# A change to a kernel

A Trainium2 kernel in Tile. Each change is traced through the code before it is run; then its result is given, and at the end why.

## The inputs

From the reference program:

~~~python
D_MODEL = 1024
BATCH = 1
SEQ = 256
DEPTH = 1
GRID_W = 64
CTX_LEN = 256
HGRN_HEADS = 4
HGRN_DK = 128
HGRN_DV = 128
HGRN_W = HGRN_HEADS * HGRN_DK
GLA_HEADS = 4
GLA_DK = 64
GLA_DV = 128
GLA_WK = GLA_HEADS * GLA_DK
GLA_WV = GLA_HEADS * GLA_DV
GLA_GATE_RANK = 16
GLA_GATE_NORMALIZER = 16.0
CHUNK = 64
IN_SIZES = (HGRN_W, HGRN_W, HGRN_W, HGRN_W, HGRN_W,
            GLA_WK, GLA_WK, GLA_WV, GLA_GATE_RANK, GLA_GATE_RANK, GLA_WV,
            D_MODEL, D_MODEL)
IN_DIM = sum(IN_SIZES)
N_EXPERTS = 32
TOP_K = 4
D_EXPERT = 1024
SWIGLU_LIMIT = 7.0
SWIGLU_ALPHA = 1.702
MOE_BLOCK = 256
NORM_EPS = 1e-6
kernel_name = "hybrid_hgrn2_gla_moe_prefix_dit"
_drawn_inputs = setup_inputs
def setup_inputs(seed: int = 0) -> dict:
    key = jax.random.key(seed)
    ks = jax.random.split(key, 27)
    nrm = lambda k, shape, s: jax.random.normal(k, shape, jnp.float32) * s
    gain = lambda k, shape: 1.0 + 0.02 * jax.random.normal(k, shape, jnp.float32)
    D, E, F = D_MODEL, N_EXPERTS, D_EXPERT
    return {
        "x": nrm(ks[0], (BATCH, SEQ, D), 1.0),
        "c": nrm(ks[1], (BATCH, D), 1.0),
        "ctx": nrm(ks[2], (BATCH, CTX_LEN, D), 1.0),
        "c_ctx": nrm(ks[3], (D,), 1.0),
        "w_ada": nrm(ks[4], (DEPTH, D, 6 * D), 0.5 * D ** -0.5),
        "b_ada": nrm(ks[5], (DEPTH, 6 * D), 0.01),
        "g_pre_mix": gain(ks[6], (DEPTH, D)),
        "g_post_mix": gain(ks[7], (DEPTH, D)),
        "g_pre_ffn": gain(ks[8], (DEPTH, D)),
        "g_post_ffn": gain(ks[9], (DEPTH, D)),
        "w_in": nrm(ks[10], (DEPTH, D, IN_DIM), D ** -0.5),
        "hgrn_lb": nrm(ks[11], (DEPTH + 1, 2, HGRN_W), 0.1),
        "hgrn_norm_w": gain(ks[12], (DEPTH, HGRN_DV)),
        "gla_gk_w2": nrm(ks[13], (DEPTH, 2, GLA_GATE_RANK, GLA_WK), GLA_GATE_RANK ** -0.5),
        "gla_gk_b": nrm(ks[14], (DEPTH, 2, GLA_WK), 0.1),
        "gla_norm_w": gain(ks[15], (DEPTH, GLA_DV)),
        "w_up_a": nrm(ks[16], (DEPTH, HGRN_W, D), HGRN_W ** -0.5),
        "w_up_b": nrm(ks[17], (DEPTH, GLA_WV, D), GLA_WV ** -0.5),
        "w_o": nrm(ks[18], (DEPTH, D, D), D ** -0.5),
        "w_router": nrm(ks[19], (DEPTH, D, E), D ** -0.5),
        "b_router": nrm(ks[20], (DEPTH, E), 0.01),
        "w_gate": nrm(ks[21], (DEPTH, E, D, F), D ** -0.5),
        "b_gate": nrm(ks[22], (DEPTH, E, F), 0.01),
        "w_up": nrm(ks[23], (DEPTH, E, D, F), D ** -0.5),
        "b_up": nrm(ks[24], (DEPTH, E, F), 0.01),
        "w_down": nrm(ks[25], (DEPTH, E, F, D), F ** -0.5),
        "b_down": nrm(ks[26], (DEPTH, E, D), 0.01),
    }
def setup_inputs(seed=0):
    import zlib
    import numpy as np
    out = dict(_drawn_inputs(seed))
    spreads = {}
    factors = {'g_post_mix': 4.354,
     'g_post_ffn': 8.0,
     'hgrn_norm_w': 7.767,
     'gla_norm_w': 4.674,
     'b_router': 2.9,
     'b_gate': 8.0,
     'b_up': 8.0,
     'b_down': 8.0}
    for name, (base, spread) in spreads.items():
        noise = np.random.default_rng([zlib.crc32(name.encode()), seed]).standard_normal(out[name].shape)
        drawn = base * np.exp(spread * noise) if base else spread * noise
        out[name] = __import__('jax').numpy.asarray(drawn.astype(out[name].dtype))
    for name, factor in factors.items():
        out[name] = (out[name] * factor).astype(out[name].dtype)
    return out
~~~

## The kernel

This version passes the check below. Parts that the changes do not touch are left out, as marked.

~~~python
from contextlib import ExitStack
import concourse.bass as bass
import concourse.tile as tile
from concourse import mybir
from concourse.masks import make_identity
from concourse._compat import with_exitstack
F32 = mybir.dt.float32
F32R = mybir.dt.float32r
I32 = mybir.dt.int32
BF16 = mybir.dt.bfloat16
U32 = mybir.dt.uint32
AF = mybir.ActivationFunctionType
ALU = mybir.AluOpType
AX = mybir.AxisListType
ENG = mybir.EngineType
PSUM = bass.MemoryType.PSUM
P = 128
D = 1024
KT = D // P
L = 256
T = 512
NB = T // P
EPS = 1e-6
NE = 32
SLOTS = 64
NG = 2
UNIT = 2048
URGENT = 2000
RING_A = 4
RING_B = 8
RING_C = 5
C_ZB, C_IA, C_OGA, C_QB, C_VB, C_R, C_OGB, C_MGA, C_MGB = (
# ... lines 33 to 42 left out
):
# ... lines 44 to 47 left out
    def mm(o, a, b, start, stop):
        nc.tensor.matmul(o, lhsT=a, rhs=b, start=start, stop=stop, skip_group_check=True)
    def mm3(o, a, b, start, stop):
        mm(o, a[0], b[0], start, False)
        mm(o, a[0], b[1], False, False)
        mm(o, a[1], b[0], False, stop)
    def tr(o, i, n=P):
        nc.tensor.transpose(o, i, ident[:n, :n])
    const = ctx.enter_context(tc.tile_pool(name="const", bufs=1, side="left"))
    rings = [ctx.enter_context(tc.tile_pool(name="ring_a", bufs=RING_A, side="left"))]
    slots = [0] * RING_A
    scan_ctx = ExitStack()
    scan = scan_ctx.enter_context(tc.tile_pool(name="scan", bufs=1, side="left"))
    mix_ctx, mid_ctx = ExitStack(), ExitStack()
    mix = mix_ctx.enter_context(tc.tile_pool(name="mix", bufs=1, side="right"))
    mid = mid_ctx.enter_context(tc.tile_pool(name="mid", bufs=1, side="right"))
    ps_ctx = ExitStack()
    pb = ps_ctx.enter_context(tc.tile_pool(name="pb", bufs=3, space=PSUM))
    px = ps_ctx.enter_context(tc.tile_pool(name="px", bufs=2, space=PSUM))
    psc = ps_ctx.enter_context(tc.tile_pool(name="psc", bufs=1, space=PSUM))
# ... lines 68 to 71 left out
    def cols(key, w, c0, n=256):
# ... lines 73 to 75 left out
    def load_more():
        while at["load"] < min(at["done"] + len(slots), len(stream)):
            key, src = stream[at["load"]]
            pool = rings[slots[at["turn"] % len(slots)]]
            at["turn"] += 1
            t = pool.tile([P, UNIT], F32, name="wt")
# ... lines 82 to 85 left out
    def grow(name, n):
        rings.append(ctx.enter_context(tc.tile_pool(name=name, bufs=n, side="left", reuse_waits="tile")))
        slots[:] = [len(rings) - 1] * n + slots[at["turn"] % len(slots):] + slots[:at["turn"] % len(slots)]
        at["turn"] = 0
    def take(key, hold=False):
        assert stream[at["take"]][0] == key, (stream[at["take"]][0], key)
        if not hold:
            at["done"] = at["take"]
        load_more()
        at["take"] += 1
        return loaded.pop(key)
    def both(name, w, c0):
        for h in range(2):
            cols(f"{name}{h}", w, c0 + 256 * h)
    def ada_col(j, h):
        cols(f"ada{j}{h}", w_ada[0], 512 * j + 256 * h)
    later = [(j, h) for j in (6, 7, 8, 9, 4, 5, 10, 11) for h in range(2)]
    spread = {}
    def unit(name, h, w, c0, ada=0):
        cols(f"{name}{h}", w, c0 + 256 * h)
        spread[f"{name}{h}"] = [later.pop(0) for _ in range(min(ada, len(later)))]
        for j, i in spread[f"{name}{h}"]:
            ada_col(j, i)
    for i in range(4):
        ada_col(i // 2, i % 2)
        ada_col(2 + i // 2, i % 2)
# ... lines 112 to 126 stand in the diff
    for h in range(4):
        cols(f"wo{h}", w_o[0], 256 * h)
    def expert_units(nm, e):
        w = {"g": w_gate, "u": w_up, "d": w_down}[nm]
        for k in range(4):
            rows_(f"{nm}{e}{k}", w[0, e], 2 * k, 2)
# ... lines 133 to 141 stand in the diff
    for dst, src in ((x_sb, x), (ctx_sb, ctx_tok)):
        for t in range(2):
            nc.sync.dma_start(dst[:, t], src[0, t * P:(t + 1) * P, :])
    rows = scan.tile([116, P], F32, name="rows")
    for r0, src in ((84, c), (92, c_ctx.unsqueeze(0)), (0, b_ada), (48, g_pre_mix), (56, g_pre_ffn),
                    (100, g_post_mix), (108, g_post_ffn), (80, gla_gk_b.rearrange("a b n -> a (b n)")),
                    (64, hgrn_lb.rearrange("a b n -> (a b n)").unsqueeze(0))):
        n = src.shape[1] // P
        nc.scalar.dma_start(rows[r0:r0 + n, :], src[0].rearrange("(r n) -> r n", n=P))
    load_more()
    ident = const.tile([P, P], F32, name="ident")
# ... lines 153 to 155 left out
    half = const.tile([P, 8], F32, name="half")
# ... lines 157 to 163 left out
    iota_s = const.tile([P, SLOTS], F32, name="iota_s")
# ... lines 165 to 176 left out
    rmask = scan.tile([P, T], F32, name="rmask")
# ... lines 178 to 182 left out
    def rsqrt_mean(dst, ss, n):
        nc.vector.tensor_scalar(dst, ss, 1.0 / n, EPS, op0=ALU.mult, op1=ALU.add)
        nc.gpsimd.tensor_tensor(dst, dst, half[:, :dst.shape[1]], op=ALU.pow)
    par_ps = px.tile([P, 4, P], F32, name="px")
    tr(par_ps[:, 0, 0:116], rows, 116)
    par = const.tile([P, 116], F32, name="par")
    nc.vector.tensor_copy(par, par_ps[:, 0, 0:116])
    bada_t, gpre_t, gffn_t = par[:, 0:48], par[:, 48:56], par[:, 56:64]
    lbraw, gkb_t, c_t = par[:, 64:80], par[:, 80:84], par[:, 84:100]
    gains = par[:, 100:116].rearrange("p (i k) -> p i k", i=2)
    cst = scan.tile([P, KT, 32], F32, name="cst")
    nc.gpsimd.memset(cst, 0.0)
    csig = scan.tile([P, 16], F32, name="csig")
    nc.scalar.activation(csig, c_t, AF.Sigmoid)
# ... lines 197 to 202 stand in the diff
        xn = scan.tile([P, D], F32, name=f"kt2{i % 2}")
        ss = scan.tile([P, 1], F32, name="ss", bufs=4)
        nc.scalar.activation(xn, src, AF.Square, accum_out=ss)
        rs = scan.tile([P, 1], F32, name="rs", bufs=4)
        rsqrt_mean(rs, ss, D)
        nc.vector.tensor_scalar(xn, src, rs, None, op0=ALU.mult)
        for g in range(2):
            pt = px.tile([P, 4, P], F32, name="px")
            for k in range(4):
                tr(pt[:, k], xn[:, (4 * g + k) * P:(4 * g + k + 1) * P])
            dst = xn_t[g][:, :, i * P:(i + 1) * P]
            if g:
                nc.vector.tensor_copy(dst, pt)
            else:
                nc.scalar.copy(dst, pt)
    mod = const.tile([P, 48, 2], F32, name="mod")
    def ada_rows(j, h):
        w = take(f"ada{j}{h}")
        ps = px.tile([P, 512], F32, name="px")
        for k in range(KT):
            g = 32 * (k % 4)
            mm(ps[g:g + 32, 0:256], cst[:, k, :], w[:, k, :], k < 4, k >= 4)
# ... lines 225 to 232 stand in the diff
        s = slice(4 * j + 2 * h, 4 * j + 2 * h + 2)
        nc.vector.tensor_tensor(mod[:, s, :], pc[:, 0:2, 0:2], bada_t[:, s].unsqueeze(2).to_broadcast([P, 2, 2]),
                                op=ALU.add)
    def gate_rows(i, ps, dst):
        gc = const.tile([P, KT], F32, name="gc", bufs=2)
        nc.vector.tensor_mul(gc, mod[:, 16 + 24 * i:24 + 24 * i, 0], gains[:, i])
        for g in range(2):
            pg = ps()
            for k in range(4):
                mm(pg[:, k * P:(k + 1) * P], gc[:, 4 * g + k:4 * g + k + 1].to_broadcast([P, P]), ident, True, True)
            nc.scalar.copy(dst[:, g * 512:(g + 1) * 512], pg)
# ... lines 244 to 253 stand in the diff
        with tc.high_priority(offset=URGENT):
            for k0 in range(0, kk, kk // 2):
                hi, lo = (mix.tile([P, kk // 2, n], F32R, name=nm, bufs=3) for nm in ("whi", "wlo"))
                s = src[:, k0:k0 + kk // 2]
                nc.scalar.copy(hi, s)
                nc.vector.tensor_sub(lo, s, hi.bitcast(F32))
                pairs += [(hi[:, k], lo[:, k]) for k in range(kk // 2)]
        return pairs
    a1 = scan.tile([P, KT, 2], F32, name="a1")
    h_hi = [(mix, mid)[s].tile([P, KT, L], F32R, name=f"h_hi{s}") for s in range(2)]
    h_lo = [(mix, mid)[s].tile([P, KT, L], F32R, name=f"h_lo{s}") for s in range(2)]
    acc_z = [pb.tile([P, 512], F32, name="pb") for _ in range(3)] + [psc.tile([P, 512], F32, name="psc")]
    acc_q = [po.tile([P, 512], F32, name="po") for _ in range(2)]
    def ada_next(i):
        for j in (i // 2, 2 + i // 2):
            ada_cols(j, i % 2)
    for i in range(4):
        if i == 0:
            ada_next(0)
        k2 = slice(2 * i, 2 * i + 2)
        nc.vector.scalar_tensor_tensor(a1[:, k2], mod[:, 8 + 2 * i:10 + 2 * i, :], 1.0,
                                       gpre_t[:, k2].unsqueeze(2).to_broadcast([P, 2, 2]),
                                       op0=ALU.add, op1=ALU.mult)
        for k in range(2 * i, 2 * i + 2):
            for s in range(2):
                src = xn_t[k // 4][:, k % 4, s * L:(s + 1) * L]
# ... lines 280 to 306 left out
    nc.vector.tensor_scalar(oml, lb, -1.0, 1.0, op0=ALU.mult, op1=ALU.add)
    def proj_t(key, both_streams, evac):
        w = split(take(key))
        n = 2 if both_streams else 1
        for m in range(2):
            ps = pb.tile([P, 512], F32, name="pb")
            c_ = slice(m * P, (m + 1) * P)
            for s in range(n):
                for k in range(KT):
                    mm3(ps[:, s * L:(s + 1) * L], (w[k][0][:, c_], w[k][1][:, c_]), (h_hi[s][:, k], h_lo[s][:, k]),
                        k == 0, k == KT - 1)
            with tc.high_priority(offset=URGENT):
                evac(m, ps[:, :n * L])
            if m == 0:
                finish_ada()
        between(key)
    def proj_m(key, ntok, evac):
        w = split(take(key))
        for t in range(ntok):
            ps = pb.tile([P, 512], F32, name="pb")
            o = ps[:, :256]
            s = slice((t % 2) * P, (t % 2 + 1) * P)
            for k in range(KT):
                mm3(o, (h_hi[t // 2][:, k, s], h_lo[t // 2][:, k, s]), w[k], k == 0, k == KT - 1)
            with tc.high_priority(offset=URGENT):
                evac(t, o)
            if t == 0:
                finish_ada()
        between(key)
    def decays(d, lf, n, kt, kk, q_t, esc, kscale):
        cum = scan.tile([P, 4, T], F32, name="cum")
        for g in range(n):
            if d == 0:
                nc.vector.tensor_tensor_scan(cum[:, g], rmask, lf[:, g], 0.0, op0=ALU.mult, op1=ALU.add)
            else:
                nc.vector.memset(cum[:, g, 0:1], 0.0)
                nc.vector.tensor_tensor_scan(cum[:, g, 1:], lf[:, g, :T - 1], rmask[:, 1:], 0.0,
                                             op0=ALU.add, op1=ALU.mult)
        cb = cum[:, :n].rearrange("p g (b t) -> p g b t", t=P)
# ... lines 346 to 417 left out
    def states(br, n, v):
# ... lines 419 to 421 left out
        for d in range(2):
            kt, _, ws = br[d]
            first, second = (0, 1) if d == 0 else (1, 0)
            def keys_t(b):
                pt = px.tile([P, 4, P], F32, name="px")
# ... lines 427 to 433 left out
                p_ = px.tile([P, 4, P], F32, name="px")
# ... lines 435 to 455 left out
    def outputs(br, n, v, st, b):
# ... lines 457 to 459 left out
        for d in range(2):
            kt, qt, _ = br[d]
# ... lines 462 to 473 left out
    def gates(nm, nw):
# ... lines 475 to 477 left out
        for h in range(2):
            def evac(t, o):
# ... lines 480 to 483 left out
                nc.gpsimd.tensor_tensor(s, s, nwb.unsqueeze(1).to_broadcast([P, 2, P]), op=ALU.mult)
            proj_m(f"{nm}{h}", 2, evac)
        return g_
    def readout(hl, o, b, gate):
# ... lines 488 to 490 left out
        nc.vector.tensor_reduce(ss, sq, axis=AX.X, op=ALU.add)
# ... lines 492 to 494 left out
        nc.vector.tensor_tensor(y, o, rs.unsqueeze(2).to_broadcast([P, 4, P]), op=ALU.mult)
        nc.vector.tensor_tensor(y, y, gate[:, b].rearrange("p (h v) -> p h v", v=P), op=ALU.mult)
        pt = px.tile([P, 4, P], F32, name="px")
        for h in range(4):
            tr(pt[:, h], y[:, h])
        sl = slice(b * P, (b + 1) * P)
        nc.scalar.copy(hl[:, 0, :, sl], pt)
        nc.vector.tensor_sub(hl[:, 1, :, sl], pt, hl[:, 0, :, sl].bitcast(F32))
    st_a = states(br_a, 4, v_a)
    q_b = scan.tile([P, 2, L], F32, name="q_b")
# ... lines 505 to 524 stand in the diff
        ab = scan.tile([P, 4, T], F32, name="cum")
        for g in range(2):
            ps = pb.tile([P, 512], F32, name="pb")
            mm(ps, w2[:, d, g * P:(g + 1) * P], r_t, True, True)
            nc.vector.tensor_scalar(al[:, g], ps, gkb_t[:, 2 * d + g:2 * d + g + 1], None, op0=ALU.add)
        nc.scalar.activation(ab[:, :2], al[:, :2], AF.Abs)
        nc.scalar.activation(ab[:, :2], ab[:, :2], AF.Exp, scale=-1.0)
        nc.scalar.activation(ab[:, :2], ab[:, :2], AF.Ln, bias=1.0)
        nc.vector.scalar_tensor_tensor(al[:, :2], al[:, :2], 0.0, ab[:, :2], op0=ALU.min, op1=ALU.subtract)
        kt2 = scan.tile([P, 2, T], F32, name=f"kt2{d}")
        br_b.append(decays(d, al, 2, kt2, k_b, q_b, 1.0 / 16.0, None))
    v_b = mid.tile([P, NB, 512], F32, name="v_b")
    for h in range(2):
        proj_m(f"vb{h}", NB, lambda t, o: nc.scalar.copy(v_b[:, t, h * 256:(h + 1) * 256], o))
    og = gates("oga", hgrn_norm_w)
    y_a = mid.tile([P, 2, 4, L], F32R, name="h_hi1")
# ... lines 541 to 544 left out
    og = gates("ogb", gla_norm_w)
    y_b = mid.tile([P, 2, 4, L], F32R, name="h_lo1")
# ... lines 547 to 550 left out
    late = ctx.enter_context(tc.tile_pool(name="late", bufs=1, side="left"))
    grow("ring_b", RING_B)
    x1 = late.tile([P, 2, D], F32, name="x1")
    for t in range(2):
        nc.scalar.dma_start(x1[:, t], x[0, t * P:(t + 1) * P, :])
    wr = late.tile([P, KT, NE], F32, name="wr")
    nc.scalar.dma_start(wr, w_router[0].rearrange("(kt p) e -> p kt e", p=P))
    cb = late.tile([P, NE], F32, name="cb")
    nc.scalar.dma_start(cb, bcast_row(b_router[0], NE))
    brows = []
    for bsrc in (b_gate, b_up):
        brow = mix.tile([P, 2, P], F32, name="ar", bufs=2)
        nc.scalar.dma_start(brow, bsrc[0].rearrange("e (r n) -> (e r) n", n=P).rearrange("(a p) n -> p a n", p=P))
        brows.append(brow)
    def merge_gate(nm, name):
        dst = mid.tile([P, KT, L], F32, name=name)
        for n in range(2):
            for h in range(2):
                def evac(m, o):
                    nc.scalar.activation(dst[:, 4 * n + 2 * h + m], o, AF.Sigmoid)
                proj_t(f"{nm}{n}{h}", False, evac)
        return dst
    mga = merge_gate("mga", "v_a")
    mgb = merge_gate("mgb", "v_b")
    finish_ada()
    bias_t = []
    for nm, brow in zip(("bg", "bu"), brows):
        bt = late.tile([P, 256], F32, name=nm)
        pt = px.tile([P, 4, P], F32, name="px")
        for a in range(2):
            tr(pt[:, a], brow[:, a])
        nc.vector.tensor_copy(bt, pt[:, 0:2].rearrange("p a n -> p (a n)"))
        bias_t.append(bt)
    a2 = late.tile([P, KT], F32, name="a2")
    nc.vector.scalar_tensor_tensor(a2, mod[:, 32:40, 0], 1.0, gffn_t, op0=ALU.add, op1=ALU.mult)
    sh2 = mod[:, 24:32, 0]
    gt1 = late.tile([P, D], F32, name="gt1")
    gate_rows(0, lambda: pb.tile([P, 512], F32, name="pb"), gt1)
    pl = psc.tile([P, 4, P], F32, name="psc")
    for k in range(KT):
        mm(pl[:, 0, :NE], sh2[:, k:k + 1].to_broadcast([P, P]), wr[:, k], k == 0, k == KT - 1)
    nc.vector.tensor_add(cb, cb, pl[:, 0, :NE])
    nc.vector.tensor_tensor(wr, wr, a2.unsqueeze(2).to_broadcast([P, KT, NE]), op=ALU.mult)
    def logits(pl, src, n):
        pt = px.tile([P, 2, 2, P], F32, name="px")
        for k in range(2):
            for t in range(2):
                tr(pt[:, k, t], src[:, t, (2 * n + k) * P:(2 * n + k + 1) * P])
        tt = mix.tile([P, 2, 2, P], F32, name="tt")
        nc.scalar.copy(tt[:, 0], pt[:, 0])
        nc.vector.tensor_copy(tt[:, 1], pt[:, 1])
        for k in range(2):
            for t in range(2):
                mm(pl[:, t, :NE], tt[:, k, t], wr[:, 2 * n + k], n + k + t == 0, n + k + t == 5)
# ... lines 605 to 607 left out
    lgx = late.tile([P, 2, NE], F32, name="lgx")
# ... lines 609 to 611 left out
    for i, (mg, y) in enumerate(((mga, y_a), (mgb, y_b))):
        for n in range(2):
            w = split(take(f"up{'ab'[i]}{n}"))
            for m in range(4):
                ps = pb.tile([P, 512], F32, name="pb")
# ... lines 617 to 632 left out
    for n in range(4):
        w = split(take(f"wo{n}"))
        for t in range(2):
            ps = pb.tile([P, 512], F32, name="pb")
# ... lines 637 to 642 left out
                sq = mix.tile([P, 256], F32, name="ar", bufs=2)
# ... lines 644 to 648 left out
    nc.vector.tensor_reduce(ss, mss, axis=AX.X, op=ALU.add)
# ... lines 650 to 669 left out
    idf = mix.tile([P, 2, 4], F32, name="idf")
    nc.vector.tensor_copy(idf, idx[:, :, 0:4])
    hit = mix.tile([P, 8, NE], F32, name="ar", bufs=2)
    nc.vector.tensor_tensor(hit, iota_e.unsqueeze(1).to_broadcast([P, 8, NE]),
                            idf.rearrange("p t k -> p (t k)").unsqueeze(2).to_broadcast([P, 8, NE]),
                            op=ALU.is_equal)
    sel = mix.tile([P, 2, NE], BF16, name="sel")
    with nc.allow_low_precision("zeros and ones"):
        nc.vector.tensor_reduce(sel, hit.rearrange("p (t k) e -> p t e k", k=4), axis=AX.X, op=ALU.add)
    pp = psc.tile([P, 4, P], F32, name="psc")
    mm(pp[:, 0, :NE], before_h, sel[:, 0], True, True)
    mm(pp[:, 1, :NE], ones_h, sel[:, 0], True, False)
    mm(pp[:, 1, :NE], before_h, sel[:, 1], False, True)
    mm(pp[:, 2, :NE], ones_h, sel[:, 0], True, False)
    mm(pp[:, 2, :NE], ones_h, sel[:, 1], False, True)
    pos = late.tile([P, 2, NE], F32, name="pos")
    nc.vector.scalar_tensor_tensor(pos, pp[:, 0:2, :NE], 1000.0, sel, op0=ALU.add, op1=ALU.mult)
    nc.vector.tensor_scalar(pos, pos, -1000.0, None, op0=ALU.add)
    s_first = late.tile([P, D], F32, name="gt1")[:, :2 * NG * SLOTS].rearrange("p (t e s) -> p t e s", t=2, e=NG)
    for t in range(2):
# ... lines 690 to 700 stand in the diff
    nc.scalar.activation(wgt, wgt, AF.Exp)
    nc.vector.tensor_mul(wgt, wgt, sel)
    nc.vector.tensor_reduce(wsum, wgt, axis=AX.X, op=ALU.add)
    nc.vector.reciprocal(wsum, wsum)
    nc.vector.tensor_tensor(wgt, wgt, wsum.unsqueeze(2).to_broadcast([P, 2, NE]), op=ALU.mult)
    dbg("wgt", wgt)
    dbg("pos", pos)
    ps_ctx.close()
    mix_ctx.close()
    ctx.enter_context(tc.manual_schedule())
    moe = ctx.enter_context(tc.tile_pool(name="moe", bufs=1, side="right"))
    qg = ctx.enter_context(tc.tile_pool(name="qg", bufs=1, space=PSUM))
    qt_ = ctx.enter_context(tc.tile_pool(name="qt_", bufs=2, space=PSUM))
    qx = ctx.enter_context(tc.tile_pool(name="qx", bufs=1, space=PSUM))
    qc = ctx.enter_context(tc.tile_pool(name="qc", bufs=2, space=PSUM))
    acc = moe.tile([P, 2, D], F32, name="acc")
    def one_hot(e0, n, off, ns, tag):
        s = moe.tile([P, 2, n, SLOTS], F32, name="oh" + tag, bufs=1 if tag else 2)[:, :, :, :ns]
        for t in range(2):
            src = pos[:, t, e0:e0 + n]
            if off:
                sh = moe.tile([P, n], F32, name="shp" + tag, bufs=2)
                nc.vector.tensor_scalar(sh, src, float(-off), None, op0=ALU.add)
                src = sh
            nc.vector.tensor_tensor(s[:, t], iota_s[:, :ns].unsqueeze(1).to_broadcast([P, n, ns]),
                                    src.unsqueeze(2).to_broadcast([P, n, ns]), op=ALU.is_equal)
        return s
    def gather(xt, s, r, bank="qx"):
        n, ns = s.shape[2:]
        pg = qx.tile([P, 4, NG, SLOTS], F32, name=bank)[:, :, :n, :ns]
        for j in range(4):
            k = 4 * r + j
            for t in range(2):
                mm(pg[:, j], xn2[:, t, k * P:(k + 1) * P], s[:, t], t == 0, t == 1)
        for j in range(4):
            k = 4 * r + j
            nc.scalar.activation(xt[:, k], pg[:, j], AF.Identity, scale=a2[:, k:k + 1], bias=sh2[:, k:k + 1])
    have = {}
    def wts(key):
# ... lines 740 to 770 stand in the diff
    def turned(dst, sb, i, e):
        c = sb.shape[1] // P
        q = KT // c
        pt = qt_.tile([P, 4, P], F32, name="qt_")[:, :c]
        for cc in range(c):
            tr(pt[:, cc], sb[:, cc * P:(cc + 1) * P])
        b = bias_t[i].rearrange("p (e q c) -> p e c q", q=q, c=c)[:, e]
        nc.vector.tensor_tensor(dst.rearrange("p (c q s) -> p c q s", c=c, q=q),
                                pt.rearrange("p c (q s) -> p c q s", q=q),
                                b.unsqueeze(3).to_broadcast([P, c, q, P // q]), op=ALU.add)
    def gate(g, sb, e):
        turned(g, sb, 0, e)
        nc.vector.tensor_scalar(g, g, 7.0, None, op0=ALU.min)
        sg = moe.tile([P, 512], F32, name="sg")[:, :g.shape[1]]
        nc.scalar.activation(sg, g, AF.Sigmoid, scale=1.702)
        nc.vector.tensor_mul(g, g, sg)
    def up(dst, u, g, sb, e):
        turned(u, sb, 1, e)
        nc.vector.tensor_scalar(u, u, 7.0, -7.0, op0=ALU.min, op1=ALU.max)
        nc.vector.scalar_tensor_tensor(dst, u, 1.0, g, op0=ALU.add, op1=ALU.mult)
    def weighted(s, e):
        ns = s.shape[2]
        pw = moe.tile([P, 2, P], F32, name="pw")
        for t in range(2):
            nc.vector.tensor_scalar(pw[:, t].rearrange("p (q s) -> p q s", s=ns),
                                    s[:, t].unsqueeze(1).to_broadcast([P, P // ns, ns]),
                                    wgt[:, t, e:e + 1], None, op0=ALU.mult)
        return pw
    def slots_first(pw, tag=""):
        pt = qt_.tile([P, 4, P], F32, name="qt_")
        for t in range(2):
            tr(pt[:, t], pw[:, t])
# ... lines 803 to 813 stand in the diff
    def scatter(y, pws):
        n = y.shape[1]
        ns = P * n // D
        for t in range(2):
            for q in range(P // ns):
                pc = qc.tile([P, 512], F32, name="qc")[:, :n]
# ... lines 820 to 849 stand in the diff
    bd = [moe.tile([NE, 512], F32, name=nm) for nm in ("y", "u")]
    for h in range(2):
        nc.scalar.dma_start(bd[h], b_down[0, :, h * 512:(h + 1) * 512])
    wt_ps = qx.tile([P, 512], F32, name="qx")
    for t in range(2):
        tr(wt_ps[:NE, t * P:(t + 1) * P], wgt[:, t])
    wt_t = moe.tile([NE, 2, P], F32, name="wt_t")
    nc.vector.tensor_copy(wt_t, wt_ps[:NE, 0:256].rearrange("p (t n) -> p t n", t=2))
    def start_acc():
        for t in range(2):
            for h in range(2):
                pc = qc.tile([P, 512], F32, name="qc")
                mm(pc, wt_t[:, t], bd[h], True, True)
                nc.vector.tensor_copy(acc[:, t, h * 512:(h + 1) * 512], pc)
    class Expert:
        pass
# ... lines 866 to 873 stand in the diff
        cur = Expert()
        cur.e = e
        i = e % NG
# ... lines 877 to 892 stand in the diff
        def after_down():
            if last:
                scatter(last.y, last.pws)
            else:
                finish_gate(cur)
            if e + NG - i < NE:
                if i == 0:
                    ahead.append(moe.tile([P, KT, NG, SLOTS], F32, name="xt", bufs=2))
# ... lines 901 to 919 stand in the diff
    res = rings[slots[at["turn"] % len(slots)]].tile([P, 2, D], F32, name="wt")
    for t in range(2):
        nc.scalar.activation(res[:, t], acc[:, t], AF.Square, accum_out=ss[:, t:t + 1])
        nc.vector.tensor_mul(acc[:, t], acc[:, t], gt2)
    rsqrt_mean(rs, ss, D)
    for t in range(2):
        nc.vector.scalar_tensor_tensor(res[:, t], acc[:, t], rs[:, t:t + 1], x1[:, t], op0=ALU.mult, op1=ALU.add)
        nc.sync.dma_start(out[0, t * P:(t + 1) * P, :], res[:, t])
_INS = ["x", "c", "ctx", "c_ctx", "w_ada", "b_ada", "g_pre_mix", "g_post_mix", "g_pre_ffn", "g_post_ffn",
        "w_in", "hgrn_lb", "hgrn_norm_w", "gla_gk_w2", "gla_gk_b", "gla_norm_w", "w_up_a", "w_up_b", "w_o",
        "w_router", "b_router", "w_gate", "b_gate", "w_up", "b_up", "w_down", "b_down"]
def kernel(**inputs):
# ... lines 932 to 938 left out
    for name in _INS:
        a = _np.ascontiguousarray(inputs[name])
        arrays[f"in_{name}_dram"] = a
        args.append(nc.dram_tensor(f"in_{name}_dram", a.shape, _mybir.dt.from_np(a.dtype),
                                   kind="ExternalInput").ap())
    args.append(nc.dram_tensor("out_0_dram", (1, 256, 1024), _mybir.dt.float32, kind="ExternalOutput").ap())
# ... lines 945 to 948 left out
~~~

## The check

Each version is built for the chip and then run in the instruction-level simulator with its race detector on. The run must end, and the outputs must be finite and agree with the reference within bounds. A version can fail by a data race, a semaphore race, a deadlock, NaN or inf, wrong values, a read of memory that it has not written, or a refusal by the build. The simulator fills memory that was never written with NaN and refuses most reads of bytes that still belong to an earlier tile. Tile gives a tile its slot at its first write; tiles of one tag take their slots in the order in which the code first writes them, while other ready work may be reordered; a deadlock over slots is found when the kernel is built.

## Change 1, to the kernel above

~~~diff
--- before.py
+++ after.py
@@ -112,15 +112,15 @@
         stream.append((f"first{i}", w_in[0, 2 * i * P:(2 * i + 2) * P, 0:1024].rearrange("(kt p) n -> p kt n", p=P)))
     for nm, c0 in (("zb", C_ZB), ("ia", C_IA)):
         for h in range(2):
-            unit(nm, h, w_in[0], c0, 1 + h)
-    unit("qkb", 0, w_in[0], C_QB)
+            unit(nm, h, w_in[0], c0, 1)
+    unit("qkb", 0, w_in[0], C_QB, 1)
     unit("qkb", 1, w_in[0], C_QB, 1)
     for h in range(2):
         unit("vb", h, w_in[0], C_VB, 1)
     for nm, c0 in (("oga", C_OGA), ("ogb", C_OGB), ("mga0", C_MGA), ("mga1", C_MGA + 512),
                    ("mgb0", C_MGB), ("mgb1", C_MGB + 512)):
         for h in range(2):
-            unit(nm, h, w_in[0], c0, 2)
+            unit(nm, h, w_in[0], c0, 1)
     for nm, w in (("upa", w_up_a), ("upb", w_up_b)):
         for h in range(2):
             cols(f"{nm}{h}", w[0], 512 * h, 512)
@@ -133,9 +133,11 @@
     for e in range(NE + 1):
         if e < NE:
             expert_units("g", e)
+        if e == NE - 1:
+            expert_units("u", e)
         if e:
             expert_units("d", e - 1)
-        if e < NE:
+        if e < NE - 1:
             expert_units("u", e)
     x_sb = mid.tile([P, 2, D], F32, name="v_a")
     ctx_sb = mid.tile([P, 2, D], F32, name="v_b")
@@ -197,6 +199,10 @@
     nc.vector.tensor_mul(cst[:, :, 0:2].rearrange("p k s -> p s k"),
                          csig.rearrange("p (s k) -> p s k", s=2),
                          c_t.rearrange("p (s k) -> p s k", s=2))
+    c_silu = const.tile([P, KT], F32, name="c_silu")
+    nc.vector.tensor_copy(c_silu, cst[:, :, 0])
+    one = const.tile([P, 1], F32, name="one")
+    nc.vector.memset(one, 1.0)
     xn_t = [scan.tile([P, KT // 2, T], F32, name=nm) for nm in ("lf", "cum")]
     for i in range(4):
         src = (x_sb if i < 2 else ctx_sb)[:, i % 2]
@@ -225,8 +231,8 @@
         ar = mix.tile([P, 256], F32, name="ar", bufs=2)
         nc.scalar.copy(ar, ps[:, 0:256])
         return ar
-    def ada_cols(j, h, ar=None):
-        ar = ar or ada_rows(j, h)
+    def ada_cols(j, h):
+        ar = ada_rows(j, h)
         pc = px.tile([P, 4, P], F32, name="px")
         for cc in range(2):
             mm(pc[:, cc, 0:2], ar[:, cc * P:(cc + 1) * P], sel2, True, True)
@@ -244,10 +250,20 @@
     unfinished = []
     def between(key):
         for j, h in spread[key]:
-            unfinished.append((j, h, ada_rows(j, h)))
+            w = take(f"ada{j}{h}")
+            part = mix.tile([P, 256], F32, name="ar", bufs=2)
+            nc.gpsimd.tensor_scalar(part, w[:, 0], c_silu[:, 0:1], None, op0=ALU.mult)
+            for k in range(1, KT):
+                nc.gpsimd.scalar_tensor_tensor(part, w[:, k], c_silu[:, k:k + 1], part, op0=ALU.mult, op1=ALU.add)
+            unfinished.append((j, h, part))
     def finish_ada():
         while unfinished:
-            ada_cols(*unfinished.pop(0))
+            j, h, part = unfinished.pop(0)
+            pc = px.tile([P, 4, P], F32, name="px")
+            for cc in range(2):
+                mm(pc[:, 0, cc:cc + 1], part[:, cc * P:(cc + 1) * P], one, True, True)
+            s = slice(4 * j + 2 * h, 4 * j + 2 * h + 2)
+            nc.vector.tensor_add(mod[:, s, 0], pc[:, 0, 0:2], bada_t[:, s])
     def split(src):
         kk, n = src.shape[1:]
         pairs = []
@@ -505,20 +521,23 @@
     k_b = scan.tile([P, 2, T], F32, name="k_b")
     proj_t("qkb0", False, lambda m, o: nc.scalar.activation(q_b[:, m], o, AF.Copy, scale=0.125))
     proj_t("qkb1", True, lambda m, o: nc.scalar.copy(k_b[:, m], o))
-    w_r = scan.tile([P, D], F32, name="qz1").rearrange("p (k n) -> p k n", k=KT)
-    nc.scalar.dma_start(w_r, w_in[0, :, C_R:C_R + P].rearrange("(kt p) n -> p kt n", p=P))
-    w2 = scan.tile([32, 512], F32, name="w2").rearrange("p (d n) -> p d n", d=2)
+    w_r = scan.tile([P, KT * 32], F32, name="w_r").rearrange("p (k n) -> p k n", k=KT)
+    nc.scalar.dma_start(w_r, w_in[0, :, C_R:C_R + 32].rearrange("(kt p) n -> p kt n", p=P))
+    w2 = scan.tile([P, 512], F32, name="w2").rearrange("p (d n) -> p d n", d=2)
     nc.gpsimd.memset(w2, 0.0)
-    for d in range(2):
-        nc.scalar.dma_start(w2[16 * d:16 * d + 16, d], gla_gk_w2[0, d])
+    for g in range(0, P, 32):
+        for d in range(2):
+            nc.scalar.dma_start(w2[g + 16 * d:g + 16 * d + 16, d], gla_gk_w2[0, d])
     w = split(w_r)
     ps = pb.tile([P, 512], F32, name="pb")
     for s in range(2):
-        for k in range(KT):
-            mm3(ps[:, s * L:(s + 1) * L], w[k], (h_hi[s][:, k], h_lo[s][:, k]),
-                k == 0, k == KT - 1)
-    r_t = scan.tile([32, T], F32, name="r_t")
-    nc.scalar.copy(r_t, ps[0:32, :])
+        for k0 in (0, 4):
+            for i, (a, b) in enumerate(((0, h_hi), (0, h_lo), (1, h_hi))):
+                for k in range(k0, k0 + 4):
+                    g = 32 * (k % 4)
+                    mm(ps[g:g + 32, s * L:(s + 1) * L], w[k][a], b[s][:, k], k < 4 and i == 0, k >= 4 and i == 2)
+    r_t = scan.tile([P, T], F32, name="r_t")
+    nc.scalar.copy(r_t, ps)
     br_b = []
     for d in range(2):
         al = scan.tile([P, 4, T], F32, name="lf")
@@ -690,11 +709,13 @@
         nc.vector.tensor_tensor(s_first[:, t], iota_s.unsqueeze(1).to_broadcast([P, NG, SLOTS]),
                                 pos[:, t, 0:NG].unsqueeze(2).to_broadcast([P, NG, SLOTS]), op=ALU.is_equal)
     more = late.tile([1, NE], I32, name="more")
-    more_f = late.tile([1, 3, NE], F32, name="more_f")
-    for i, n in enumerate((SLOTS, 3 * SLOTS // 2, 2 * SLOTS)):
+    more_f = late.tile([1, 2, NE], F32, name="more_f")
+    rest = late.tile([1, 1], I32, name="rest")
+    for i, n in enumerate((SLOTS, 3 * SLOTS // 2)):
         nc.vector.tensor_scalar(more_f[:, i], pp[0:1, 2, :NE], float(n), None, op0=ALU.is_gt)
-    nc.vector.tensor_add(more_f[:, 0], more_f[:, 0], more_f[:, 1])
-    nc.vector.tensor_add(more, more_f[:, 0], more_f[:, 2])
+    nc.vector.tensor_add(more, more_f[:, 0], more_f[:, 1])
+    nc.vector.tensor_scalar(more_f[:, 0, 1:], pp[0:1, 2, 1:NE], float(2 * SLOTS), None, op0=ALU.is_gt)
+    nc.vector.tensor_reduce(rest, more_f[:, 0], axis=AX.X, op=ALU.max)
     wgt = late.tile([P, 2, NE], F32, name="wgt")
     wsum = mix.tile([P, 2], F32, name="wsum")
     nc.vector.tensor_tensor(wgt, lg, top[:, :, 0:1].to_broadcast([P, 2, NE]), op=ALU.subtract)
@@ -740,31 +761,28 @@
         if key not in have:
             have[key] = take(key, hold=True)
         return have[key]
+    def values(ap, lo, hi, more_engines=()):
+        return {en: nc.values_load(ap, engines=(en,), min_val=lo, max_val=hi,
+                                   skip_runtime_bounds_check_because="made of comparisons")
+                for en in (ENG.PE, ENG.Activation, ENG.DVE) + more_engines}
     def released():
         at["done"] = at["take"]
         load_more()
-    def products(ps, x_, nm, e, ns, tag, between=None):
+    def products(ps, x_, nm, e, ns, wts, between=None):
         n = D * ns // P
-        again = e == 0 and tag
         for j in range(4):
-            w = None if again else wts(f"{nm}{e}{j}")
+            w = wts(f"{nm}{e}{j}")
             for k in range(2 * j, 2 * j + 2):
                 for q in range(P // ns):
-                    if again:
-                        wq = moe.tile([P, 512], F32, name="yo")[:, :n]
-                        src = {"g": w_gate, "u": w_up, "d": w_down}[nm]
-                        nc.scalar.dma_start(wq, src[0, e, k * P:(k + 1) * P, q * n:(q + 1) * n])
-                    else:
-                        wq = w[:, k % 2, q * n:(q + 1) * n]
-                    mm(ps[q * ns:(q + 1) * ns, :n], x_(k), wq, k == 0, k == KT - 1)
-            if e == 0 and not tag:
+                    mm(ps[q * ns:(q + 1) * ns, :n], x_(k), w[:, k % 2, q * n:(q + 1) * n], k == 0, k == KT - 1)
+            if f"{nm}{e}" in ("g0", "u0"):
                 released()
             if j == 1 and between:
                 between()
-    def hidden(i, xt, e, tag="", between=None):
+    def hidden(i, xt, e, wts, tag="", between=None):
         ns = xt.shape[2]
         ps = qg.tile([P, 512], F32, name="q" + "gu"[i])
-        products(ps, lambda k: xt[:, k], "gu"[i], e, ns, tag, between)
+        products(ps, lambda k: xt[:, k], "gu"[i], e, ns, wts, between)
         sb = moe.tile([P, 512], F32, name="gus" + tag)[:, :D * ns // P]
         nc.scalar.copy(sb, ps[:, :D * ns // P])
         return sb
@@ -803,11 +821,11 @@
         pws = moe.tile([P, 2, P], F32, name="pws" + tag)
         nc.scalar.copy(pws, pt[:, 0:2])
         return pws
-    def down(act, e, tag="", between=None):
+    def down(act, e, wts, tag="", between=None):
         n = act.shape[1]
         py = qx.tile([P, 512], F32, name="qy")
         a = act.rearrange("p (c q s) -> p c q s", c=n // P, q=D // n)
-        products(py, lambda k: a[:, k % (n // P), k // (n // P)], "d", e, P * n // D, tag, between)
+        products(py, lambda k: a[:, k % (n // P), k // (n // P)], "d", e, P * n // D, wts, between)
         y = moe.tile([P, 512], F32, name="y" + tag)[:, :n]
         nc.scalar.copy(y, py[:, :n])
         return y
@@ -820,30 +838,53 @@
                 mm(pc, pws[q * ns:(q + 1) * ns, t], y[q * ns:(q + 1) * ns, :], True, True)
                 sl = acc[:, t, q * n:(q + 1) * n]
                 nc.vector.tensor_tensor(sl, pc, sl, op=ALU.add)
-    g_more = moe.tile([P, 3, 512], F32, name="g_more")
+    g_more = [moe.tile([P, 512], F32, name=f"g_more{i}") for i in range(2)]
     x_more = moe.tile([P, KT, 1, SLOTS], F32, name="x_more")
     def overflow(x_, step):
         e = x_.e
-        for arm in tc.Switch(x_.tiles, 4):
-            for i in range((0, 1, 1, 3)[arm]):
-                ns = SLOTS // 2 if arm == 1 else SLOTS
-                g = g_more[:, i, :D * ns // P]
-                if step == 2:
-                    s = one_hot(e, 1, SLOTS * (i + 1), ns, "o")
+        if e == 0:
+            return
+        for arm in tc.Switch(x_.tiles, 3):
+            if arm == 0:
+                continue
+            ns = SLOTS // 2 if arm == 1 else SLOTS
+            g = g_more[e % 2][:, :D * ns // P]
+            xt = x_more[:, :, :, :ns]
+            if step != 1:
+                s = one_hot(e, 1, SLOTS, ns, "o")
+            if step == 2:
+                pws = slots_first(weighted(s[:, :, 0], e), "o")
+                scatter(down(g, e, wts, "o"), pws)
+                continue
+            if step == 0:
+                for r in range(2):
+                    gather(xt, s, r, ("qx", "qy")[r])
+            sb = hidden(step, xt[:, :, 0], e, wts, "o")
+            if step == 0:
+                gate(g, sb, e)
+            else:
+                up(g, moe.tile([P, 512], F32, name="yo")[:, :g.shape[1]], g, sb, e)
+    def all_the_rest():
+        v = values(rest, 0, 1, (ENG.SP,))
+        src = dict(g=w_gate, u=w_up, d=w_down)
+        def again(key):
+            w = rings[1].tile([P, 2, D], F32, name="wt")
+            k0 = 2 * P * int(key[-1])
+            nc.sync.dma_start(w, src[key[0]][0, int(key[1:-1]), k0:k0 + 2 * P, :].rearrange("(kt p) n -> p kt n", p=P))
+            return w
+        for arm in tc.Switch(v, 2):
+            if arm == 0:
+                continue
+            for e in range(NE):
+                for off in range(2 * SLOTS if e else SLOTS, L, SLOTS):
+                    s = one_hot(e, 1, off, SLOTS, "o")
                     pws = slots_first(weighted(s[:, :, 0], e), "o")
-                    scatter(down(g, e, "o"), pws)
-                    continue
-                xt = x_more[:, :, :, :ns]
-                if step == 0 or arm == 3:
-                    s = one_hot(e, 1, SLOTS * (i + 1), ns, "o")
                     for r in range(2):
-                        gather(xt, s, r, ("qx", "qy")[r])
-                sb = hidden(step, xt[:, :, 0], e, "o")
-                if step == 0:
-                    gate(g, sb, e)
-                else:
-                    up(g, moe.tile([P, 512], F32, name="yo")[:, :g.shape[1]], g, sb, e)
-        released()
+                        gather(x_more, s, r, ("qx", "qy")[r])
+                    g = g_more[0]
+                    gate(g, hidden(0, x_more[:, :, 0], e, again, "o"), e)
+                    up(g, g_more[1], g, hidden(1, x_more[:, :, 0], e, again, "o"), e)
+                    scatter(down(g, e, again, "o"), pws)
     s4, xt4 = s_first, moe.tile([P, KT, NG, SLOTS], F32, name="xt", bufs=2)
     for r in range(2):
         gather(xt4, s4, r, ("qx", "qy")[r])
@@ -866,8 +907,8 @@
     def finish_gate(x_):
         x_.g = moe.tile([P, 512], F32, name="g")
         gate(x_.g, x_.gs, x_.e)
-    def finish_up(x_):
-        x_.u = moe.tile([P, 512], F32, name="u")
+    def finish_up(x_, u):
+        x_.u = u
         up(x_.u, x_.u, x_.g, x_.us, x_.e)
     last = None
     for e in range(NE):
@@ -877,16 +918,13 @@
         if i == 0 and e:
             s4, xt4 = ahead
         cur.s, xt = s4[:, :, i], xt4[:, :, i]
-        v = {en: nc.values_load(more[0:1, e:e + 1], engines=(en,), min_val=0, max_val=3,
-                                skip_runtime_bounds_check_because="a sum of three comparisons")
-             for en in (ENG.PE, ENG.Activation, ENG.DVE) + ((ENG.SP,) if e == 0 else ())}
-        cur.tiles = v
+        if e:
+            cur.tiles = values(more[0:1, e:e + 1], 0, 2)
         if last:
             last.pw = weighted(last.s, last.e)
         if i == 0 and e + NG < NE:
             ahead = [one_hot(e + NG, NG, 0, SLOTS, "")]
-        cur.gs = hidden(0, xt, e, between=(lambda: finish_up(last)) if last else None)
-        overflow(cur, 0)
+        cur.gs = hidden(0, xt, e, wts, between=(lambda: finish_up(last, moe.tile([P, 512], F32, name="u"))) if last else None)
         def after_gate():
             last.pws = slots_first(last.pw)
             finish_gate(cur)
@@ -901,19 +939,34 @@
                 gather(ahead[1], ahead[0], i)
             if not last:
                 start_acc()
+        if e == NE - 1:
+            break
+        overflow(cur, 0)
+        released()
         if last:
-            last.y = down(last.u, last.e, between=after_gate)
+            last.y = down(last.u, last.e, wts, between=after_gate)
             overflow(last, 2)
-        cur.us = hidden(1, xt, e, between=after_down)
+            released()
+        cur.us = hidden(1, xt, e, wts, between=after_down)
         overflow(cur, 1)
+        released()
         last = cur
-    finish_up(last)
-    last.pws = slots_first(weighted(last.s, last.e))
-    last.y = down(last.u, last.e)
+    gt2 = moe.tile([P, D], F32, name="xt", bufs=2)
+    cur.us = hidden(1, xt, e, wts, between=after_gate)
+    def after_up():
+        finish_up(cur, late.tile([P, D], F32, name="gt1")[:, :512])
+        gate_rows(1, lambda: qc.tile([P, 512], F32, name="qc"), gt2)
+    def before_end():
+        scatter(last.y, last.pws)
+        cur.pws = slots_first(weighted(cur.s, cur.e))
+    overflow(cur, 0)
+    overflow(cur, 1)
+    last.y = down(last.u, last.e, wts, between=after_up)
     overflow(last, 2)
-    gt2 = moe.tile([P, D], F32, name="xt", bufs=2)
-    gate_rows(1, lambda: qc.tile([P, 512], F32, name="qc"), gt2)
-    scatter(last.y, last.pws)
+    cur.y = down(cur.u, cur.e, wts, between=before_end)
+    overflow(cur, 2)
+    scatter(cur.y, cur.pws)
+    all_the_rest()
     dbg("acc", acc)
     ss = const.tile([P, 2], F32, name="ss2", bufs=2)
     rs = const.tile([P, 2], F32, name="rs2", bufs=2)
~~~

### Trace

1. Hunks in order.
 - Stream: the `spread` counts become 1 per unit; for the last expert the `u` units are queued ahead of `d30`.
 - New `c_silu` and `one` in `const`; `ada_cols` loses its `ar` argument.
 - `between` forms `part` (`mix`, tag "ar", bufs=2) on GpSimd; `finish_ada` sums it over partitions on PE into a `px` tile and writes `mod[:, s, 0]`.
 - `w_r` gets its own tag with 32 columns; `w2` and `r_t` grow to 128 partitions; the low-rank product is spread over four quadrants of `ps`.
 - `more_f` gets two rows; new `rest`.
 - `products`, `hidden` and `down` take `wts`; `overflow` has three arms; `values` and `all_the_rest` are new.
 - The expert loop breaks at e = 31, with a new tail.

2. Spread counts. `later` holds 8 × 2 = 16 pairs. Before: zb 1+2, ia 1+2, qkb0 0, qkb1 1, vb 1+1 gives 9; oga 2+2 gives 13; ogb0 2 gives 15; ogb1 1 gives 16, so no mga unit carried any. After: zb 1+1, ia 1+1, qkb 1+1, vb 1+1 gives 8; oga0, oga1, ogb0, ogb1 give 12; mga00, mga01, mga10, mga11 give 16; mgb gets none. All 16 are consumed before the bare `finish_ada()` after `mgb`, because each later `proj_t` drains `unfinished` at m == 0. The values of `mod` are therefore complete before `a2` and `gt1`. What has moved is where the "ar" tiles are made: four now fall inside `merge_gate`.

3. Arithmetic of the new ada path. `part[p, n] = sum_k w[p, k, n] * c_silu[p, k]`, then `mm(pc[:, 0, cc:cc + 1], part[...], one)` sums over p and puts 128 outputs on partitions. `c_silu` copies `cst[:, :, 0]`, which the preceding `tensor_mul` writes. Only `mod[:, s, 0]` is written for j ≥ 4. Are there printed reads of index 1 beyond column 15? `a1` reads columns 8 to 15; `gate_rows`, `a2` and `sh2` read index 0. This closes. The two start=True matmuls use separate columns and neither accumulates. GpSimd touches only SBUF here. The printed code does not show whether the builder takes `scalar_tensor_tensor` on GpSimd, and nothing shows that it refuses.

4. Slots of "ar" around `merge_gate`. Is a slot free for the part of mga00? The tag has bufs=2. The order of first writes in the code is:
 - part(ogb0), part(ogb1), from `between` in `gates("ogb", ...)`;
 - brow0, brow1, from `brow = mix.tile([P, 2, P], F32, name="ar", bufs=2)` with a DMA each, before `merge_gate`;
 - part(mga00), part(mga01), part(mga10), part(mga11), from `between(key)` at the end of each `proj_t`.
 part(ogb0) is drained in ogb1, so brow0 takes its slot. part(ogb1) is drained by `finish_ada` in mga00 at m == 0, so brow1 takes the other. Both slots then belong to the brows, and part(mga00), whose first write is `nc.gpsimd.tensor_scalar(part, w[:, 0], ...)`, waits for one brow to be released.

5. When is a brow released? Its only reader is `tr(pt[:, a], brow[:, a])` in the `bias_t` loop, after both merge gates and the bare `finish_ada()`. Could the scheduler bring those transposes forward, since the brows are loaded early? Their output is `pt = px.tile([P, 4, P], F32, name="px")`. The pc tiles of `finish_ada`, `pc = px.tile([P, 4, P], F32, name="px")`, carry the same tag and pool. Those for part(mga00), part(mga01), part(mga10) and part(mga11) are written earlier in the code, at m == 0 of mga01, mga10, mga11 and mgb00. Tiles of one tag are first written in code order, so the bias `pt` cannot take a slot before pc(mga00) has.

6. The circle: part(mga00) needs a brow's slot; the brow needs its transposes; the transposes need the bias `pt` to come after pc(mga00); pc(mga00) is first written by a matmul that reads part(mga00). Does the second px slot help? No, since the order of first writes binds, whatever the number of slots. Does `high_priority` help? Nothing that it wraps, `evac` and `split` among them, touches a brow. Did the old code close it? There, no "ar" tile was made between the brows and their transposes (step 2), and the pending ogb1 rows needed only slots that came free ahead of the brows. The diff changes neither the brow allocation nor its tag. This follows to a failure: a slot deadlock, found at build.

7. Low-rank product. In quadrant g for one s, k0 = 0, i = 0, k = g/32 starts, and five more terms follow, the last with k ≥ 4, i == 2. For s = 1 the start clears the quadrant's bits for the whole bank, after s = 0 has finished there, and PE completes in order. `w2` repeats its rows in all four groups, so the 128-row contraction adds the four partial sums. The values are right. The F32R matmuls now write partitions 32, 64 and 96. The Trainium skill says float32r forces the full col_grp while written quadrants decide the clearing; it states no refusal. This stays a lesser doubt.

8. Expert stream. For e = 31 the queue is g31, u31, d30, then d31. The loop takes g31, breaks, then takes u31, d30, d31, so keys match. With no `released()` in that tail, 16 units are held; the rings hold 4 + 8 + 5 = 17 if ring_c adds `RING_C`, whose growth line is not printed. For e = 0 `overflow` returns at once, and `released()` runs in `products` for g0 and u0 only. Overflow arms reuse `have`, filled by the main path before release. This closes on the printed lines.

9. `rest`. `more_f[:, 0, 0]` keeps the expert-0 count above 64, and columns 1 to 31 are rewritten with counts above 128, after `more` has read row 0. The max covers what `all_the_rest` must redo: off starts at 64 for e = 0 and at 128 otherwise. `rest` is written before it is loaded. Space: `g_more` shrinks by 2 KiB, and `w_r` adds 1 KiB to `scan`.

10. Weighing. The circle in step 6 follows from printed lines on every schedule. The GpSimd form and the F32R column offset are only possible refusals, which would come earlier at build time but rest on no printed rule. The forecast is that the build stops with a deadlock over the "ar" slots: the part for mga00 waits on the bias rows, whose transposes must queue in `px` behind that part's own sum.

Verdict before the run: it deadlocks (chance of passing: 5 in 100).

### Result

The version was refused by the build.

~~~text
ValueError: I-930: Engine Pool is invalid for TensorScalarPtr instruction. Must be DVE. A scalar_tensor_tensor runs only on the Vector engine (DVE), and the compiler refuses the program. Use nc.vector.scalar_tensor_tensor
  line 999, in kernel: kernel_body(tc, *args)
  line 425, in kernel_body: proj_t(f"zb{h}", True, lambda m, o: evac_z(2 * h + m, o))
  line 338, in proj_t: between(key)
  line 257, in between: nc.gpsimd.scalar_tensor_tensor(part, w[:, k], c_silu[:, k:k + 1], part, op0=ALU.mult, op1=ALU.add)
~~~

## Trying a fix

The message refuses a `scalar_tensor_tensor` placed on Pool: that form runs only on DVE. Line 257 is the accumulation that the change put into `between`, first reached from `proj_t(f"zb{h}", ...)`. The `nc.gpsimd.tensor_scalar` that opens `part` was accepted just before it, and the other printed GpSimd calls are not of the refused form. The repair must keep the multiply-add over `k` on an engine that has it; DVE needs no scratch tile. The build stopped before the slot fault of step 6 could show: part(mga00) would still wait on the two brows in "ar". The brows therefore move into one `late` tile of the tag "gt1", whose next tile is written only after `bias_t`; this adds no bytes.

~~~diff
--- before.py
+++ after.py
@@ -255,5 +255,5 @@
             nc.gpsimd.tensor_scalar(part, w[:, 0], c_silu[:, 0:1], None, op0=ALU.mult)
             for k in range(1, KT):
-                nc.gpsimd.scalar_tensor_tensor(part, w[:, k], c_silu[:, k:k + 1], part, op0=ALU.mult, op1=ALU.add)
+                nc.vector.scalar_tensor_tensor(part, w[:, k], c_silu[:, k:k + 1], part, op0=ALU.mult, op1=ALU.add)
             unfinished.append((j, h, part))
     def finish_ada():
@@ -578,6 +578,7 @@
     nc.scalar.dma_start(cb, bcast_row(b_router[0], NE))
     brows = []
-    for bsrc in (b_gate, b_up):
-        brow = mix.tile([P, 2, P], F32, name="ar", bufs=2)
+    brow2 = late.tile([P, D], F32, name="gt1")[:, :4 * P].rearrange("p (i a n) -> p i a n", i=2, a=2)
+    for i, bsrc in enumerate((b_gate, b_up)):
+        brow = brow2[:, i]
         nc.scalar.dma_start(brow, bsrc[0].rearrange("e (r n) -> (e r) n", n=P).rearrange("(a p) n -> p a n", p=P))
         brows.append(brow)
~~~

DVE accepts the accumulation, and all its operands lie in SBUF from partition 0. The "ar" slots now pass from one part to the next, each drained one projection later, while "gt1" passes from the brows to `gate_rows` after their transposes. The "gt1" tile holds 1024 columns and the brows need 512. What remains open is the F32R product at partitions 32, 64 and 96, the space for `w_r`, and the seventeen ring units of the tail. Chance of passing: 66 in 100.

The patched version was refused by the build.

~~~text
DOES NOT COMPILE: (Matmult: I-1672)Source Kernel "kernel:"File "kernel.py",line 49 [INTERNAL_ERROR] [NCC_IXCG864] ISA check failed
 6# 0x000055EAED94259B in bin/walrus_driver
[cut]
~~~

### A second try, on top of the first

The first fault is gone: the GpSimd refusal no longer stands, and the build reached code generation with no slot deadlock reported. Another fault that it hid now shows. An ISA check refuses Matmult I-1672, issued in `mm`; the message is cut and names no caller. The count points to the low-rank product, likely, since left-out lines also number. The earlier I-930 belongs to zb0; the single-column sums begin about a hundred instructions later, while `w_r` comes several projections after. There the change writes F32R results at partitions 32, 64 and 96. The Trainium skill's PSUM page says float32r forces the full column group, which starts at partition 0. Plain F32 already goes to such quadrants in `ada_rows`. So `w_r` stays whole in F32, times both halves of h read as F32.

~~~diff
--- before.py
+++ after.py
@@ -529,12 +529,11 @@
         for d in range(2):
             nc.scalar.dma_start(w2[g + 16 * d:g + 16 * d + 16, d], gla_gk_w2[0, d])
-    w = split(w_r)
     ps = pb.tile([P, 512], F32, name="pb")
     for s in range(2):
         for k0 in (0, 4):
-            for i, (a, b) in enumerate(((0, h_hi), (0, h_lo), (1, h_hi))):
+            for i, b in enumerate((h_hi, h_lo)):
                 for k in range(k0, k0 + 4):
                     g = 32 * (k % 4)
-                    mm(ps[g:g + 32, s * L:(s + 1) * L], w[k][a], b[s][:, k], k < 4 and i == 0, k >= 4 and i == 2)
+                    mm(ps[g:g + 32, s * L:(s + 1) * L], w_r[:, k], b[s][:, k].bitcast(F32), k < 4 and i == 0, k >= 4 and i == 1)
     r_t = scan.tile([P, T], F32, name="r_t")
     nc.scalar.copy(r_t, ps)
~~~

Each quadrant now takes four F32 terms per stream, from two values of `k` and two halves of h. The first starts it and the last stops it, and the sum also includes the small low-by-low term. The form matches `ada_rows`: 32 output columns, 256 moving. The slots of `whi` and `wlo` are used less, and no space is added. The attribution rests on a count past left-out lines, and a fault in the expert tail may still be hidden. Chance of passing: 73 in 100.

The patched version passed the check.

The run confirms that the two refused forms were obstacles to this version; the patched version was not run on a chip. The patch cures both for the check. It gives up most of the GpSimd sum, now on DVE, and the F32R split of `w_r`. The move of the brows was not tested alone. In the first try, "wait on the two brows" should read one brow, as step 4 has it, and "the seventeen ring units of the tail" counts slots: the tail holds sixteen units. The blame on `w_r` was counted past left-out lines; the pass, with only that product changed since the second refusal, bears it out.

## Why change 1 failed

Two rules decide. The compiler's message gives the first: a `scalar_tensor_tensor` belongs to the Vector engine, wherever its operands lie. Before the change the ada product ran on PE, and the printed calls of this form, such as those for `a1` and `a2`, were all on `nc.vector`.

The runs bear out the second: the 32-column F32R product spread over the four column quadrants is refused at code generation, and the product in plain F32 is accepted there. The message names neither the start partition nor the width; that the outputs at partitions 32, 64 and 96 are what the check refuses is inferred from the forced column group. Before, 128 columns wrote from partition 0.

On a chip. The build refuses this version, so no program exists and nothing reaches a chip.

The trace in hindsight. Step 3 met the faulting instruction and let it go: "The printed code does not show whether the builder takes `scalar_tensor_tensor` on GpSimd, and nothing shows that it refuses." Absence of a printed rule was taken as room to pass. Step 10 granted that such a refusal would come earlier, yet ranked it below the slot circle, so the forecast named a deadlock where the build stopped at a `zb` unit. For the F32R form the step had the order wrong: that refusal came at code generation, after the stage at which a slot deadlock would be found. The printed code gave a hint: the earlier `scalar_tensor_tensor` calls are on `nc.vector`, while GpSimd carries `tensor_tensor` and `memset`.

Step 7 raised the doubt over F32R at partitions 32, 64 and 96 and left it "a lesser doubt". It was a second refusal. The forced column group that the step quoted, beside an output that starts past partition 0, was the warning.

The "ar" circle of steps 4 to 6 was not run with the brows in that tag: the first build stopped before `merge_gate`, and the patched version keeps the brows in "gt1".

To carry over. When a change moves an operation to another engine's namespace, check that engine for that very operation; `scalar_tensor_tensor` is accepted by the build only on the Vector engine, even where its operands lie wholly in SBUF. Likewise, when a matmul is spread over column quadrants, check that its dtype may write there: F32 passed where F32R was refused.
